# A change to a kernel

A Trainium2 kernel in raw Bass. Each change is traced through the code before it is run; then its result is given, and at the end why.

## The inputs

From the reference program:

~~~python
D_MODEL = 1024
BATCH = 1
SEQ = 512
DEPTH = 1
EPS = 1e-6
ATTN_GROUPS = ((128, 1), (512, 4), (2048, 16))
N_GROUPS = 3
HEADS_PER_GROUP = 8
HEAD_DIM = 64
ATTN_WIDTH = HEADS_PER_GROUP * HEAD_DIM
N_ATTN_HEADS = N_GROUPS * HEADS_PER_GROUP
ATTN_QKV_COLS = N_GROUPS * 3 * ATTN_WIDTH
NUM_BUCKETS = 32
REL_MAX_DISTANCE = 1024
NEG_INF = -1e30
HG_HEADS = 8
HG_DK = D_MODEL // HG_HEADS
HG_DV = D_MODEL // HG_HEADS
HG_WIDTH = HG_HEADS * HG_DV
HG_CHUNK = 32
SPLIT_SIZES = (ATTN_QKV_COLS, ATTN_WIDTH, HG_WIDTH, HG_WIDTH, HG_WIDTH, HG_WIDTH, HG_WIDTH, D_MODEL, D_MODEL)
IN_COLS = ATTN_QKV_COLS + ATTN_WIDTH + 5 * HG_WIDTH + 2 * D_MODEL
DEPTH_2 = 2
GRID_W = 64
CTX_LEN = 256
ROPE_BASE = 10000.0
Q_BLOCK = 128
MLA_HEADS = D_MODEL // 128
MLA_NOPE = 64
MLA_ROPE = 32
MLA_QK = MLA_NOPE + MLA_ROPE
MLA_V = 64
Q_LORA = 3 * D_MODEL // 8
KV_LORA = D_MODEL // 4
MLA_IN = Q_LORA + KV_LORA + MLA_ROPE
CONV_CH = D_MODEL // 2
CONV_K = 31
EVEN_IN = MLA_IN + 2 * CONV_CH
def setup_inputs(seed=0):
    out = dict(first_inputs(seed))
    for name, value in second_inputs(seed + 1).items():
        if name != "x":
            out[name + "_2"] = value
    return out
def setup_inputs(seed=0):
    import zlib
    import numpy as np
    out = dict(_drawn_inputs(seed))
    spreads = {}
    factors = {'norm_w': 3.387,
     'q_norm_w': 8.0,
     'k_norm_w': 8.0,
     'rel_bias': 3.243,
     'lb_fwd': 2.718,
     'lb_bwd': 2.696,
     'hg_norm_w': 6.39,
     'ada_b_2': 3.071,
     'norm1_g_2': 4.514,
     'norm2_g_2': 3.748,
     'mla_q_norm_2': 8.0,
     'mla_w_uq_2': 3.321,
     'mla_kv_norm_2': 8.0,
     'mla_q_g_2': 8.0,
     'mla_k_g_2': 8.0,
     'cv_dw_b_2': 8.0,
     'cv_ln_g_2': 6.342,
     'cv_ln_b_2': 27.902,
     'rw_w2_2': 7.208,
     'rw_a2_2': 3.444,
     'rw_k_k_2': 200.0,
     'rw_k_a_2': 30.043,
     'rw_r_k_2': 3.926,
     'rw_gn_g_2': 64.0,
     'rw_gn_b_2': 200.0,
     'na_q_g_2': 21.482,
     'na_k_g_2': 22.069,
     'na_rpb_2': 25.338,
     'rw_a0_2': 3.941}
    for name, (base, spread) in spreads.items():
        noise = np.random.default_rng([zlib.crc32(name.encode()), seed]).standard_normal(out[name].shape)
        drawn = base * np.exp(spread * noise) if base else spread * noise
        out[name] = jnp.asarray(drawn.astype(out[name].dtype))
    for name, factor in factors.items():
        out[name] = (out[name] * factor).astype(out[name].dtype)
    return out
~~~

## The kernel

This version passes the check below. Parts that the changes do not touch are left out, as marked.

~~~python
from contextlib import ExitStack, contextmanager
import math
import numpy as np
import concourse.bass as bass
from concourse import mybir
F32 = mybir.dt.float32
I32 = mybir.dt.int32
U32 = mybir.dt.uint32
ALU = mybir.AluOpType
ACT = mybir.ActivationFunctionType
AX = mybir.AxisListType
P = 128
# ... lines 13 to 40 left out
OFF_ZGA = OFF_GB + D
OFF_ZGB = OFF_ZGA + D
MH, NOPE, ROPE, MV = 8, 64, 32, 64
MQK = NOPE + ROPE
QL, KVL = 3 * D // 8, D // 4
MLA_IN = QL + KVL + ROPE
CONV_CH, CONV_K = D // 2, 31
GRID_W = 64
RH, RN = 8, 64
RD = RH * RN
LORA = 64
RW_IN = 3 * RD + 4 * LORA + 128
NA_H, NA_D, WIN_H, WIN_W = 8, 64, 8, 16
NE = 16
CAP_X = 2 * SEQ // NE
CAP_C = 2 * CTX // NE
class Signal:
    def __init__(self, nc, name):
        self.sem = nc.alloc_semaphore(name)
        self.n = 0
    def one(self):
        self.n += 1
        return 1
    def sixteen(self):
        self.n += 16
        return 16
class Core:
    def __init__(self, nc, banks, side="left"):
        self.nc = nc
        self.side = side
        self.step = Signal(nc, f"step_done_{side}")
        self.landed = Signal(nc, f"data_landed_{side}")
        self.stored = Signal(nc, f"data_stored_{side}")
        self.filled = Signal(nc, f"bank_filled_{side}")
        self.emptied_v = Signal(nc, f"bank_emptied_by_vector_{side}")
        self.emptied_s = Signal(nc, f"bank_emptied_by_scalar_{side}")
        self.link_v = Signal(nc, f"vector_link_{side}")
        self.weights = [Signal(nc, f"weights_landed_{i}_{side}") for i in range(2)]
        self.other = None
        self.ident = None
        self.slot_free = [0, 0]
        self.chunk = 0
        self.ring = None
        self.bank = banks
        self.emptied_by = []
        self.names = 0
    def settle(self, eng):
        eng.wait_ge(self.step.sem, self.step.n)
        eng.wait_ge(self.landed.sem, self.landed.n)
        eng.wait_ge(self.stored.sem, self.stored.n)
        eng.wait_ge(self.filled.sem, self.filled.n)
        eng.wait_ge(self.emptied_v.sem, self.emptied_v.n)
        eng.wait_ge(self.emptied_s.sem, self.emptied_s.n)
    def load(self, dst, src):
        q = self.nc.sync
        q.wait_ge(self.step.sem, self.step.n)
        q.wait_ge(self.stored.sem, self.stored.n)
        q.wait_ge(self.filled.sem, self.filled.n)
        q.wait_ge(self.emptied_v.sem, self.emptied_v.n)
        q.wait_ge(self.emptied_s.sem, self.emptied_s.n)
        q.dma_start(dst, src, allow_slow_non_contiguous=True).then_inc(self.landed.sem, self.landed.sixteen())
    def store(self, dst, src):
        q = self.nc.sync
        q.wait_ge(self.step.sem, self.step.n)
        q.wait_ge(self.landed.sem, self.landed.n)
        q.wait_ge(self.emptied_v.sem, self.emptied_v.n)
        q.wait_ge(self.emptied_s.sem, self.emptied_s.n)
        q.dma_start(dst, src, allow_slow_non_contiguous=True).then_inc(self.stored.sem, self.stored.sixteen())
    @contextmanager
    def scope(self):
        with ExitStack() as es:
            def sb(name, shape, dt=F32, side=None):
                self.names += 1
                return es.enter_context(self.nc.sbuf_tensor(f"{name}_{self.side[0]}{self.names}", list(shape), dt,
                                                            side=side or self.side))
            yield sb
    def begin(self, banks):
        self.settle(self.nc.tensor)
        self.bank = banks
        self.emptied_by = []
# ... lines 121 to 127 stand in the diff
        yield other
        for eng in (nc.sync, nc.tensor, nc.vector, nc.scalar):
            other.settle(eng)
        self.begin(banks)
    @contextmanager
    def weight_ring(self, width, kt=KT):
        with self.scope() as sb:
            had = self.ring
            self.ring = [sb("weights", [P, kt, width]) for _ in range(2)]
            self.settle(self.nc.sync)
            yield
            self.ring = had
def weave(*lines):
    lines = list(lines)
    while lines:
        lines = [line for line in lines if next(line, 0)]
def linked(eng, sig, ins):
    ins.then_inc(sig.sem, sig.one())
    eng.wait_ge(sig.sem, sig.n)
def bc(ap, n):
    return bass.AP(ap.tensor, ap.offset, [list(x) for x in ap.ap] + [[0, n]])
def mid(ap, n):
    a = [list(x) for x in ap.ap]
    return bass.AP(ap.tensor, ap.offset, [a[0], [0, n]] + a[1:])
def dram(ap, offset, pattern):
    return bass.AP(ap.tensor, ap.offset + offset, [list(x) for x in pattern])
def load_rows(core, dst, src, offset, n):
    core.load(dst, dram(src, offset, [[0, P], [1, n]]))
def load_columns(core, dst, src, offset, tiles):
    core.load(dst, dram(src, offset, [[1, P], [P, tiles]]))
def products(core, n, fill, take, who=None, chunks=0, load=None, last_of=None, first_of=None, ready=False, early=()):
    who = who or (lambda i: "v")
    nc = core.nc
    sp, pe, dve, act = nc.sync, nc.tensor, nc.vector, nc.scalar
    f0, g0 = core.filled.n, len(core.emptied_by)
    v, s = core.emptied_v.n, core.emptied_s.n
    for i in range(n):
        if who(i) == "v":
            v += 1
            core.emptied_by.append((core.emptied_v.sem, v))
        else:
            s += 1
            core.emptied_by.append((core.emptied_s.sem, s))
    nb = len(core.bank)
    arrived = {}
    for c, (slot, sem, count) in enumerate(early):
        arrived[first_of(c)] = (sem, count)
        core.slot_free[slot] = f0 + last_of(c) + 1
    for c in range(len(early), chunks):
        slot = core.chunk % 2
        if core.slot_free[slot]:
            sp.wait_ge(core.filled.sem, core.slot_free[slot])
        for ins in load(sp, c, core.ring[slot]):
            ins.then_inc(core.weights[slot].sem, core.weights[slot].sixteen())
        arrived[first_of(c)] = (core.weights[slot].sem, core.weights[slot].n)
        core.slot_free[slot] = f0 + last_of(c) + 1
        core.chunk += 1
    if not ready:
        core.settle(pe)
    if any(who(i) == "v" for i in range(n)):
        core.settle(dve)
    if any(who(i) == "s" for i in range(n)):
        core.settle(act)
    for i in range(n):
        if i in arrived:
            pe.wait_ge(*arrived[i])
        if g0 + i >= nb:
            pe.wait_ge(*core.emptied_by[g0 + i - nb])
        fill(pe, i, core.bank[(g0 + i) % nb]).then_inc(core.filled.sem, core.filled.one())
    for i in range(n):
        if who(i) == "v":
            dve.wait_ge(core.filled.sem, f0 + i + 1)
            take(dve, i, core.bank[(g0 + i) % nb]).then_inc(core.emptied_v.sem, core.emptied_v.one())
    for i in range(n):
        if who(i) == "s":
            act.wait_ge(core.filled.sem, f0 + i + 1)
            take(act, i, core.bank[(g0 + i) % nb]).then_inc(core.emptied_s.sem, core.emptied_s.one())
def products_together(core, groups, fill, take):
    pe, dve = core.nc.tensor, core.nc.vector
    nb, g0, f0 = len(core.bank), len(core.emptied_by), core.filled.n
# ... lines 208 to 236 left out
    sp, width = core.nc.sync, core.ring[0].shape[2]
# ... lines 238 to 247 left out
def dense(core, xT, kt, tokens, w, c0, ncols, take, transposed=False, who=None, width=512, ready=True, tiles=None,
          early=()):
# ... lines 250 to 289 left out
def transposes(core, jobs, ident, who=None):
# ... lines 291 to 307 left out
def rstd_of(core, ss, n, eps):
    dve, act = core.nc.vector, core.nc.scalar
    step, landed, stored = core.step, core.landed, core.stored
# ... lines 311 to 323 left out
def rms_tokens(core, x, out, nt, n, ss, eps=EPS):
# ... lines 325 to 334 left out
def rms_heads_by_stages(core, x, heads, n, gain, scale=1.0):
    dve, act = core.nc.vector, core.nc.scalar
    step, landed, stored = core.step, core.landed, core.stored
# ... lines 338 to 362 left out
def rms_heads(core, x, heads, n, gain, scale=1.0):
    for _ in rms_heads_by_stages(core, x, heads, n, gain, scale):
        pass
def softmax_rows(core, s, rows, n, neg_max, den):
    dve, act = core.nc.vector, core.nc.scalar
    step, landed, stored = core.step, core.landed, core.stored
# ... lines 369 to 490 left out
def first_attention(core, I, C, X, x_landed, hT, ya, scratch):
    nc = core.nc
    dve, act = nc.vector, nc.scalar
    step, landed, stored = core.step, core.landed, core.stored
    NQ = NT * AH
    PAIRS = AH // 2
    with core.scope() as lasting:
# ... lines 498 to 501 left out
        with core.scope() as sb:
# ... lines 503 to 531 left out
            def bias_tiles():
                sp = nc.sync
                sp.wait_ge(stored.sem, stored.n)
# ... lines 535 to 712 left out
    for eng in (pe, dve, act):
# ... lines 714 to 727 left out
    for eng in (pe, dve, act, nc.sync):
# ... lines 729 to 832 left out
def gated_recurrence(core, I, C, hT, oT, spare):
# ... lines 834 to 839 left out
    with core.scope() as sb:
# ... lines 841 to 847 left out
        with core.weight_ring(256):
# ... lines 849 to 860 left out
            for d in range(2):
# ... lines 862 to 864 left out
                for h0 in range(0, HH, HB):
                    with core.scope() as sb2:
# ... lines 867 to 890 left out
                        dve.tensor_tensor(qt[:, :, :], qT[:, h0:h0 + HB, :], cum[:, :, :], ALU.mult) \
                            .then_inc(step.sem, step.one())
                        scaled = step.n
                        products(core, NT, fill, lambda e, t, bank: e.activation(ks[:, t, :], bank[:, :], ACT.Exp),
                                 lambda i: "s", ready=True)
                        yield True
                        pe.wait_ge(step.sem, scaled)
                        def fill(pe, i, bank):
                            for t in range(NT):
                                ins = pe.matmul(bank[:, t * P:t * P + P], kt[:, i, t * P:t * P + P],
                                                qt[:, i, t * P:t * P + P], start=True, stop=True)
                            return ins
                        def take(e, i, bank):
                            linked(e, core.link_v, e.memset(kt[:, i, :], 0.0))
                            return e.copy_predicated(kt[:, i, :].rearrange("p (t n) -> p t n", t=NT),
                                                     mid(lower[:, d, :], NT),
                                                     bank[:, :].rearrange("p (t n) -> p t n", t=NT))
                        products(core, HB, fill, take, ready=True)
                        core.settle(dve)
                        dve.tensor_tensor(ks[:, :, :], ks[:, :, :], k[:, :, hc:hc + HB * P], ALU.mult) \
                            .then_inc(step.sem, step.one())
                        yield True
                        core.settle(pe)
                        o_bank, kv_bank = core.bank[0:HB], core.bank[HB:HB + 2]
                        for i in range(HB):
                            for t in range(NT):
                                pe.matmul(o_bank[i][:, t * P:t * P + P], v[:, t, hc + i * P:hc + i * P + P],
                                          kt[:, i, t * P:t * P + P], start=t == 0, stop=False)
                        at = state_done.n, kv_filled.n, inter_done.n
                        def kv(i):
                            c = order[i]
                            r = slice((c % 4) * CH, (c % 4) * CH + CH)
                            if i >= 2:
                                pe.wait_ge(state_done.sem, at[0] + i - 1)
                            for hh in range(HB):
                                ins = pe.matmul(kv_bank[i % 2][:, hh * P:hh * P + P], ks[r, c // 4, hh * P:hh * P + P],
                                                v[r, c // 4, hc + hh * P:hc + hh * P + P], start=True, stop=True)
                            ins.then_inc(kv_filled.sem, kv_filled.one())
                        def update(i):
                            c, old, new = order[i], state[:, i % 2, :], state[:, (i + 1) % 2, :]
                            dve.wait_ge(kv_filled.sem, at[1] + i + 1)
                            if i == 0:
                                dve.tensor_copy(new, kv_bank[0][:, :]).then_inc(state_done.sem, state_done.one())
                                return
                            dve.wait_ge(state_done.sem, at[0] + i)
                            if i >= 2:
                                dve.wait_ge(inter_done.sem, at[2] + i - 1)
                            for hh in range(HB):
                                s = slice(hh * P, hh * P + P)
                                ins = dve.scalar_tensor_tensor(
                                    out=new[:, s], in0=old[:, s], scalar=cum[:, hh, c * CH + edge:c * CH + edge + 1],
                                    in1=kv_bank[i % 2][:, s], op0=ALU.mult, op1=ALU.add)
                            ins.then_inc(state_done.sem, state_done.one())
                        def inter(i):
                            c = order[i]
                            pe.wait_ge(state_done.sem, at[0] + i)
                            for hh in range(HB):
                                ins = pe.matmul(o_bank[hh][:, c * CH:c * CH + CH], state[:, i % 2, hh * P:hh * P + P],
                                                qt[:, hh, c * CH:c * CH + CH], start=False, stop=i == NCH - 1)
                            ins.then_inc(inter_done.sem, inter_done.one())
                        kv(0)
                        kv(1)
                        core.settle(dve)
                        update(0)
                        for i in range(1, NCH):
                            if i + 1 < NCH - 1:
                                kv(i + 1)
                            inter(i)
                            if i < NCH - 1:
                                update(i)
                            if i % 2:
                                yield True
                        dve.wait_ge(inter_done.sem, inter_done.n)
                        for i in range(HB):
                            dst, src = oT[:, h0 + i, :], o_bank[i][:, :]
                            if d == 0:
                                ins = dve.tensor_copy(dst, src)
                            else:
                                ins = dve.tensor_tensor(dst, dst, src, ALU.add)
                        ins.then_inc(step.sem, step.one())
# ... lines 971 to 977 stand in the diff
    bank = core.bank[1]
    core.settle(sp)
    core.settle(pe)
    core.settle(act)
    at = copied.n
    chunks = [(j, off, c) for j, off in enumerate((OFF_GB, OFF_ZGB, OFF_ZGA)) for c in range(0, D, W)]
    n = 0
    for j, off, c in chunks:
        if n:
            sp.wait_ge(summed.sem, n)
        weight_load(w[:, :, :], I["w_in"], KT, off + c, W)(sp).then_inc(landed.sem, landed.sixteen())
        for s in range(0, W, P):
            for half in range(2):
                yield True
                if half == 0:
                    pe.wait_ge(landed.sem, landed.n)
                    if n:
                        pe.wait_ge(copied.sem, at + n)
                for k in range(half * DEEP, half * DEEP + DEEP):
                    ins = pe.matmul(bank[:, :], w[:, k, s:s + P], hT[:, k, :], start=k == 0, stop=k == KT - 1)
            ins.then_inc(summed.sem, summed.one())
            n += 1
            act.wait_ge(summed.sem, n)
            if n > 1:
                act.wait_ge(stored.sem, 16 * (n - 1))
# ... lines 1003 to 1009 stand in the diff
    step, landed, stored = core.step, core.landed, core.stored
    with core.scope() as sb:
        hT = sb("hT", [P, KT, SEQ])
        with core.scope() as sb2:
            ya = sb2("attention_out", [P, NT, D])
            first_attention(core, I, C, X, x_landed, hT, ya, scratch)
            core.store(spill, ya[:, :, :].rearrange("p t (a n) -> p (t a) n", n=SEQ))
        core.load(C["ones"][:, :, :], I["ones"].rearrange("d s t -> s d t"))
        with core.scope() as sb2:
            oT = sb2("recurrentT", [P, HH, SEQ])
            with core.beside(6) as other, other.scope() as beside:
                w, rows = beside("gate_weights", [P, KT, 2 * P]), beside("gate_rows", [P, SEQ])
                weave(gated_recurrence(core, I, C, hT, oT, X[:, NT:NX, :].rearrange("p t (a b) -> p (t a) b", b=HB * P)),
                      gate_products(other, I, hT, w, rows, gates), modulation(other, I, C, mod_dram))
            branches_merged(core, I, C, X, oT, spill, gates)
def branches_merged(core, I, C, X, oT, spill, gates):
    nc = core.nc
    sp, pe, dve, act = nc.sync, nc.tensor, nc.vector, nc.scalar
    step, landed = core.step, core.landed
    with core.weight_ring(512), core.scope() as sb:
        sq = sb("squares", [P, HH, SEQ])
        gb, za, zb, ya, yb = (sb(name, [P, KT, SEQ]) for name in (
            "gateT", "attention_gateT", "recurrence_gateT", "attention_outT", "merged_outT"))
        w = sb("gain", [P, 1])
        one_of = sb("one_column_of_ones", [P, 2 * HH - 1])
        spread = sb("head_to_partitions", [HH, HH, P])
        rstd = sb("one_by_root", [HH, SEQ])
        gb_landed, zb_landed, za_landed, ya_landed, context_landed = (Signal(nc, f"{n}_landed") for n in (
            "recurrent_gate", "recurrence_merge_gate", "attention_merge_gate", "attention_branch", "context_rows"))
        squared, summed, shifted, rooted, gated, opened = (Signal(nc, n) for n in (
            "recurrence_squared", "heads_summed", "statistic_shifted", "statistic_rooted", "gate_ready",
            "merge_gate_ready"))
        load_columns(core, w[:, :], I["hg_norm_w"], 0, 1)
        width = core.ring[0].shape[2]
        slot = core.chunk % 2
        early = []
        sp.dma_start(gb[:, :, :], gates[0]).then_inc(gb_landed.sem, gb_landed.sixteen())
        for c in range(2):
            if c == 1:
                for dst, src, signal in ((zb, gates[1], zb_landed), (za, gates[2], za_landed),
                                         (ya, spill, ya_landed)):
                    sp.dma_start(dst[:, :, :], src).then_inc(signal.sem, signal.sixteen())
            arrived = core.weights[(slot + c) % 2]
            weight_load(core.ring[(slot + c) % 2][:, :HH, :], I["w_proj_b"], HH, c * width, width)(sp) \
                .then_inc(arrived.sem, arrived.sixteen())
            early.append(((slot + c) % 2, arrived.sem, arrived.n))
            core.chunk += 1
        sp.dma_start(X[:, NT:NX, :], I["ctx_2"][0].rearrange("(t p) d -> p t d", p=P)) \
            .then_inc(context_landed.sem, context_landed.sixteen())
        core.settle(act)
        core.settle(dve)
        core.settle(pe)
        dve.memset(one_of[:, :], 0.0).then_inc(core.link_v.sem, core.link_v.one())
        dve.wait_ge(core.link_v.sem, core.link_v.n)
        dve.memset(one_of[:, HH - 1:HH], 1.0).then_inc(shifted.sem, shifted.one())
        dve.tensor_copy(spread[:, :, :], bc(C["ident"][:HH, :HH], P)).then_inc(shifted.sem, shifted.one())
        half = HH // 2
        for a in range(0, HH, half):
            act.activation(sq[:, a:a + half, :], oT[:, a:a + half, :], ACT.Square).then_inc(squared.sem, squared.one())
        bank = core.bank[len(core.emptied_by) % len(core.bank)]
        pe.wait_ge(shifted.sem, 2)
        if len(core.emptied_by) >= len(core.bank):
            pe.wait_ge(*core.emptied_by[-len(core.bank)])
        core.emptied_by.append((shifted.sem, 3))
        for h in range(HH):
            if h % half == 0:
                pe.wait_ge(squared.sem, h // half + 1)
            ins = pe.matmul(bank[:HH, :], one_of[:, HH - 1 - h:2 * HH - 1 - h], sq[:, h, :], start=h == 0, stop=h == HH - 1)
        ins.then_inc(summed.sem, summed.one())
        dve.wait_ge(summed.sem, 1)
        dve.tensor_scalar(rstd[:, :], bank[:HH, :], 1.0 / HDK, EPS, ALU.mult, ALU.add).then_inc(shifted.sem, shifted.one())
        act.wait_ge(shifted.sem, 3)
        act.activation(rstd[:, :], rstd[:, :], ACT.Sqrt).then_inc(rooted.sem, rooted.one())
        act.wait_ge(gb_landed.sem, gb_landed.n)
        act.activation(gb[:, :, :], gb[:, :, :], ACT.Silu).then_inc(gated.sem, gated.one())
        dve.wait_ge(rooted.sem, 1)
        dve.reciprocal(rstd[:, :], rstd[:, :]).then_inc(shifted.sem, shifted.one())
        pe.wait_ge(shifted.sem, 4)
        dve.wait_ge(landed.sem, landed.n)
        def take(e, h, bank):
            linked(e, core.link_v, e.scalar_tensor_tensor(out=oT[:, h, :], in0=oT[:, h, :], scalar=w[:, 0:1],
                                                          in1=bank[:, :], op0=ALU.mult, op1=ALU.mult))
            if h == 0:
                e.wait_ge(gated.sem, 1)
            return e.tensor_tensor(oT[:, h, :], oT[:, h, :], gb[:, h, :], ALU.mult)
        products(core, HH, lambda pe, h, bank: pe.matmul(bank[:, :], spread[:, h, :], rstd[:, :], start=True, stop=True),
                 take, ready=True)
        for gate, signal in ((zb, zb_landed), (za, za_landed)):
            act.wait_ge(signal.sem, signal.n)
            act.activation(gate[:, :, :], gate[:, :, :], ACT.Sigmoid).then_inc(opened.sem, opened.one())
        pe.wait_ge(core.emptied_v.sem, core.emptied_v.n)
        def take(e, ct, t0, n, ps):
            if ct == 0:
                e.wait_ge(opened.sem, 2)
                e.wait_ge(ya_landed.sem, ya_landed.n)
            here = yb[:, ct, t0:t0 + n]
            linked(e, core.link_v, e.tensor_tensor(ya[:, ct, t0:t0 + n], ya[:, ct, t0:t0 + n], za[:, ct, t0:t0 + n], ALU.mult))
            linked(e, core.link_v, e.tensor_tensor(here, ps, zb[:, ct, t0:t0 + n], ALU.mult))
            return e.tensor_tensor(here, here, ya[:, ct, t0:t0 + n], ALU.add)
        dense(core, oT, HH, SEQ, I["w_proj_b"], 0, D, take, transposed=True, who=lambda i: "v", early=early)
        dense(core, yb, KT, SEQ, I["w_out"], 0, D,
              lambda e, tt, col, n, ps: e.tensor_tensor(X[:, tt, col:col + n], X[:, tt, col:col + n],
                                                        ps, ALU.add), who=lambda i: "v", ready=False)
        for eng in (act, dve):
            eng.wait_ge(context_landed.sem, context_landed.n)
SH1, SC1, G1, SH2, SC2, G2 = range(6)
# ... lines 1116 to 1122 stand in the diff
    per = MOD // W
    blocks = 2 * per
    with core.scope() as sb:
        rows = sb("conditions", [2 * KT, P])
        cT = sb("conditionsT", [P, 2 * KT])
        slot = sb("ada_weights", [P, W])
        mod = sb("bias_then_mod", [P, BANK])
        core.load(rows[0:KT, :], I["c_2"].rearrange("b (k p) -> (b k) p", p=P))
        core.load(rows[KT:2 * KT, :], I["c_ctx_2"].rearrange("(k p) -> k p", p=P))
        core.settle(act)
        act.activation(rows[:, :], rows[:, :], ACT.Silu).then_inc(step.sem, step.one())
        transposes(core, [(cT[:, :], [rows[:, :]])], C["ident"])
        cv = cT[:, :].rearrange("p (w k) -> p k w", w=2)
        core.settle(pe)
        core.settle(dve)
        core.settle(sp)
        bank = core.bank[0]
        at_e = emptied.n
        used = Signal(nc, "modulation_weights_used")
        biases = Signal(nc, "modulation_bias_landed")
        kept = Signal(nc, "modulation_kept")
        def load(i):
            block, k = i // KT, i % KT
            if i:
                sp.wait_ge(used.sem, i)
            sp.dma_start(slot[:, :], dram(I["ada_w_2"][block // per], k * P * MOD + block % per * W, [[MOD, P], [1, W]])) \
                .then_inc(landed.sem, landed.sixteen())
            if k == 0:
                if block:
                    sp.wait_ge(kept.sem, kept.n)
                for q in range(TILES):
                    sp.dma_start(mod[q * STRIP:q * STRIP + 2, :],
                                 dram(I["ada_b_2"], block * W + q * BANK, [[0, 2], [1, BANK]])) \
                        .then_inc(biases.sem, biases.sixteen())
        load(0)
        for i in range(blocks * KT):
            yield True
            block, k = i // KT, i % KT
            pe.wait_ge(landed.sem, landed.n)
            if block and k == 0:
                pe.wait_ge(emptied.sem, at_e + TILES * block)
            for q in range(TILES):
                ins = pe.matmul(bank[q * STRIP:q * STRIP + 2, :], cv[:, k, :], slot[:, q * BANK:q * BANK + BANK],
                                start=k == 0, stop=k == KT - 1)
            ins.then_inc(used.sem, used.one())
            if k == KT - 1:
                dve.wait_ge(used.sem, used.n)
                dve.wait_ge(biases.sem, 16 * TILES * (block + 1))
                for q in range(TILES):
                    mine = slice(q * STRIP, q * STRIP + 2)
                    dve.tensor_tensor(mod[mine, :], bank[mine, :], mod[mine, :], ALU.add) \
                        .then_inc(emptied.sem, emptied.one())
                sp.wait_ge(emptied.sem, at_e + TILES * (block + 1))
                for q in range(TILES):
                    sp.dma_start(mod_dram[block // per, :, block % per * W + q * BANK:block % per * W + (q + 1) * BANK],
                                 mod[q * STRIP:q * STRIP + 2, :]) \
# ... lines 1179 to 1185 stand in the diff
        core.load(rows[:, :], mod_dram[layer].rearrange("w (j p) -> (w j) p", p=P))
        transposes(core, [(cols, [rows[:, :]])], C["ident"])
def norm_scales(core, cols, norm_g, layer, sc, scale):
    dve = core.nc.vector
    step, landed, stored = core.step, core.landed, core.stored
    with core.scope() as sb:
        g = sb("norm_gain", [P, KT])
        load_columns(core, g[:, :], norm_g, layer * D, KT)
        core.settle(dve)
        dve.tensor_scalar(scale, cols[:, :, sc, :], 1.0, None, ALU.add).then_inc(step.sem, step.one())
        dve.wait_ge(step.sem, step.n)
        dve.tensor_tensor(scale, scale, mid(g[:, :], 2), ALU.mult).then_inc(step.sem, step.one())
def modulated(core, xn, hT, scale, cols, sh, ident, nx=NX, by_columns=False):
    jobs = []
    for k in range(KT):
        jobs.append((k, 0, 0, NT))
        if nx > NT:
            jobs.append((k, 1, NT, NX))
    def fill(pe, i, bank):
        k, w, a, b = jobs[i]
        for t in range(a, b):
            ins = pe.transpose(bank[:, (t - a) * P:(t - a) * P + P], xn[:, t, k * P:k * P + P], ident[:, :])
        return ins
    def take(eng, i, bank):
        k, w, a, b = jobs[i]
        dst, src = hT[:, k, a * P:b * P], bank[:, :(b - a) * P]
        if by_columns and w == 0:
            dst = dst.rearrange("p (c r) -> p r c", c=GRID_W)
            src = src.rearrange("p (r c) -> p r c", c=GRID_W)
        if eng is core.nc.scalar:
            return eng.activation(dst, src, ACT.Identity, bias=cols[:, w, sh, k:k + 1], scale=scale[:, w, k:k + 1])
        return eng.tensor_scalar(dst, src, scale[:, w, k:k + 1], cols[:, w, sh, k:k + 1], ALU.mult, ALU.add)
    products(core, len(jobs), fill, take, lambda i: "v" if i // (2 if nx > NT else 1) % 2 == 0 else "s")
def gated_output(core, catT, w, X, mod_dram, layer, tokens, ss):
    dve, act = core.nc.vector, core.nc.scalar
    step, link = core.step, core.link_v
    nt = tokens // P
    with core.scope() as sb:
        y = sb("mixed", [P, 2, BANK])
        g = sb("gate_rows", [P, 2, D])
        junk = sb("squares", [P, D])
        for which in range(2):
            load_rows(core, g[:, which, :], mod_dram, (layer * 2 + which) * MOD + G1 * D, D)
        base, turn = core.emptied_v.n, 0
        def take(e, tt, col, n, ps):
            nonlocal turn
            here, turn = y[:, turn % 2, :n], turn + 1
            linked(e, link, e.tensor_tensor(here, ps, g[:, tt // NT, col:col + n], ALU.mult))
            return e.tensor_tensor(X[:, tt, col:col + n], X[:, tt, col:col + n], here, ALU.add)
        core.settle(act)
        dense(core, catT, KT, tokens, w, 0, D, take, who=lambda i: "v", ready=False)
        for t in range(nt):
            act.wait_ge(core.emptied_v.sem, base + (D // BANK - 1) * nt + t + 1)
            act.activation(junk[:, :], X[:, t], ACT.Square, accum_out=ss[:, t:t + 1]).then_inc(step.sem, step.one())
            act.wait_ge(step.sem, step.n)
def route(core, I, C, X, layer, nx, cols, sel_dram, xs, normed, ahead, ss):
    nc = core.nc
    dve, act = nc.vector, nc.scalar
    step, landed, stored = core.step, core.landed, core.stored
    parts = [(0, 0, NT, CAP_X)] + ([(1, NT, NX, CAP_C)] if nx > NT else [])
    with core.scope() as sb:
        xn = sb("normed", [P, nx, D])
        scale = sb("scale", [P, 2, KT])
        rms_tokens(core, X, xn, nx, D, ss[:, 0:nx])
        for w, a, b, _ in parts:
            core.store(normed[w].rearrange("(t p) d -> p t d", p=P), xn[:, a:b, :])
        norm_scales(core, cols, I["norm2_g_2"], layer, SC2, scale[:, :, :])
        logits = sb("affinity", [P, nx, NE])
        with core.scope() as sb2:
            hT = sb2("hT", [P, KT, nx * P])
            router = sb2("router", [P, KT, NE])
            core.load(router[:, :, :], I["moe_router_2"][layer].rearrange("(k p) e -> p k e", p=P))
            modulated(core, xn, hT, scale, cols, SH2, C["ident"], nx)
            def fill(pe, t, bank):
                for k in range(KT):
                    ins = pe.matmul(bank[:, :NE], hT[:, k, t * P:t * P + P], router[:, k, :],
                                    start=k == 0, stop=k == KT - 1)
                return ins
            products(core, nx, fill, lambda e, t, bank: e.tensor_copy(logits[:, t, :], bank[:, :NE]))
        ahead()
# ... lines 1266 to 1348 left out
    plan, uses, after = [], 0, {}
# ... lines 1350 to 1530 left out
    S = CAP_X
# ... lines 1532 to 1669 left out
        for eng in (nc.sync, nc.vector):
# ... lines 1671 to 1680 left out
        sem = [Signal(nc, f"expert_weights_{layer}_{r}") for r in range(SLOTS)]
# ... lines 1682 to 1784 left out
        for eng in (pe, dve):
# ... lines 1786 to 1819 left out
def rope(core, sb, x, tables):
    dve = core.nc.vector
    step, landed, stored = core.step, core.landed, core.stored
# ... lines 1823 to 1836 left out
def attend(core, sb, name, units, width, per_head=0, head=None):
# ... lines 1838 to 1947 left out
    for eng in (pe, dve, act):
# ... lines 1949 to 1960 left out
    for eng in (pe, dve, act, nc.sync):
# ... lines 1962 to 2042 left out
def latent_attention(core, I, C, um, outT, convolution):
    nc = core.nc
    dve, act = nc.vector, nc.scalar
    step, landed, stored = core.step, core.landed, core.stored
# ... lines 2047 to 2191 left out
        products(core, len(spans), fill, take, ready=True)
# ... lines 2193 to 2225 left out
def rwkv_direction(core, d, C, U, kkT, vnat, ups, cols, consts, mats, Y):
    nc = core.nc
    dve, act = nc.vector, nc.scalar
    step, landed, stored = core.step, core.landed, core.stored
# ... lines 2230 to 2232 left out
    L, Wc, Wx, Wi, A, kf, bn, kn, S, edge, B, Q, R, Lo, N2, two = mats
# ... lines 2234 to 2445 left out
def rwkv(core, I, C, U, kkT, vnat, col, consts, room, Y, Y_b):
    nc = core.nc
    dve, act = nc.vector, nc.scalar
    step, landed, stored = core.step, core.landed, core.stored
# ... lines 2450 to 2509 left out
    sp, dve, act = nc.sync, nc.vector, nc.scalar
# ... lines 2511 to 2649 left out
def program(nc, I, out):
    core = Core(nc, [nc.alloc_psum_tensor(f"bank{i}", [P, BANK], F32) for i in range(8)])
    core.other = Core(nc, [], "right")
# ... lines 2653 to 2667 left out
    core.ident = ident
# ... lines 2669 to 2675 left out
    nc.sync.wait_ge(core.stored.sem, core.stored.n)
# ... lines 2677 to 2686 left out
    arrays, I = {}, {}
# ... lines 2688 to 2693 left out
        I[name] = nc.dram_tensor(f"in_{name}", a.shape, mybir.dt.from_np(a.dtype), kind="ExternalInput").ap()
# ... lines 2695 to 2698 left out
~~~

## The check

Each version is built for the chip and then run in the instruction-level simulator with its race detector on. The run must end, and the outputs must be finite and agree with the reference within bounds. A version can fail by a data race, a semaphore race, a deadlock, NaN or inf, wrong values, a read of memory that it has not written, or a refusal by the build. The simulator fills memory that was never written with NaN and refuses most reads of bytes that still belong to an earlier tile.

## Change 1, to the kernel above

~~~diff
--- before.py
+++ after.py
@@ -121,7 +121,7 @@
     @contextmanager
     def beside(self, own=4):
         nc, other, banks = self.nc, self.other, self.bank
-        for eng in (nc.sync, nc.vector, nc.scalar):
+        for eng in (nc.sync, nc.vector, nc.scalar, nc.gpsimd):
             self.settle(eng)
         self.begin(banks[:own])
         other.begin(banks[own:])
@@ -971,7 +971,7 @@
                         core.begin(core.bank)
 def gate_products(core, I, hT, w, out, kept):
     nc = core.nc
-    sp, pe, act = nc.sync, nc.tensor, nc.scalar
+    sp, pe, act = nc.gpsimd, nc.tensor, nc.scalar
     landed, copied = core.weights[1], core.emptied_s
     summed, stored = Signal(nc, "gate_summed"), Signal(nc, "gate_stored")
     W, DEEP = 2 * P, KT // 2
@@ -1003,7 +1003,7 @@
             act.copy(out[:, :], bank[:, :]).then_inc(copied.sem, copied.one())
             sp.wait_ge(copied.sem, at + n)
             sp.dma_start(kept[j][:, (c + s) // P, :], out[:, :]).then_inc(stored.sem, stored.sixteen())
-    sp.wait_ge(stored.sem, stored.n)
+    nc.sync.wait_ge(stored.sem, stored.n)
 def first_block(core, I, C, X, x_landed, scratch, spill, gates, mod_dram):
     nc = core.nc
     sp, dve, act = nc.sync, nc.vector, nc.scalar
@@ -1116,7 +1116,7 @@
 MOD = 6 * D
 def modulation(core, I, C, mod_dram):
     nc = core.nc
-    sp, pe, dve, act = nc.sync, nc.tensor, nc.vector, nc.scalar
+    sp, pe, dve, act = nc.gpsimd, nc.tensor, nc.vector, nc.scalar
     step, emptied, landed = core.step, core.emptied_v, core.weights[0]
     TILES, STRIP = 4, P // 4
     W = TILES * BANK
@@ -1179,7 +1179,7 @@
                         .then_inc(kept.sem, kept.sixteen())
             if i + 1 < blocks * KT:
                 load(i + 1)
-        sp.wait_ge(kept.sem, kept.n)
+        nc.sync.wait_ge(kept.sem, kept.n)
 def modulation_columns(core, C, mod_dram, layer, cols):
     with core.scope() as sb:
         rows = sb("mod_rows", [2 * 6 * KT, P])
~~~

### Trace

1. The hunks, in order.
 - `beside`: adds `nc.gpsimd` to the engines that settle on `self`'s six counters.
 - `gate_products`: `sp` becomes `nc.gpsimd`. Its `settle`, loads into `w`, stores from `out`, and waits on `summed` and `copied` move queue.
 - End of `gate_products`: the last wait on `stored` goes to `nc.sync`.
 - `modulation`: `sp` becomes `nc.gpsimd`. Loads of `slot`, bias loads into `mod` and stores to `mod_dram` move.
 - End of `modulation`: the last wait on `kept` goes to `nc.sync`.

2. Hunk 1: could the added settle hang or be ambiguous? It waits for counts already issued in program order, so it needs nothing later. Sync, vector and scalar settle there too, and `self.begin` settles tensor, so later increments follow the old totals. It also orders gpsimd after the left core's uses of memory.

3. Hunk 2: is the right side's older memory safe for gpsimd to overwrite? `w` and `rows` come from `other.scope()`. `core.settle(sp)`, with `core` being `other`, puts gpsimd behind `other`'s step, landed, stored, filled and both emptied counters. An earlier landing on `other.weights` through `products` is covered as well: tensor waited on it before the matmul that raised `filled`.

4. First gate trips. With n=0, gpsimd loads `w` and raises `weights[1]` by 16; tensor waits for that value. Strip 0: `summed`=1, act copies, `copied`=at+1, gpsimd stores, `stored`=16. Strip 1: tensor waits for at+1, and act waits `stored` ≥ 16 before rewriting `out`. For the next chunk n=2, and gpsimd waits `summed` ≥ 2 before replacing `w`. One load and one store at most are in flight per semaphore, so no partial count is borrowed. The last trip has 3 offsets × 4 chunks × 2 strips = 24 stores, so the last value is 384.

5. Hunk 3: who orders the `gates` writes before their reads? `branches_merged` reads on sync: `sp.dma_start(gb[:, :, :], gates[0])`. Sync has passed `nc.sync.wait_ge(stored.sem, stored.n)`, at 384. This wait did not go to gpsimd with the others.

6. Hunk 4, prologue. `core.load(rows...)` remains on sync with its `landed` signal; act settles on it. Gpsimd settles after the transposes. `other.emptied_s` has no gate copy yet in this first round of `weave`, so that wait has one meaning.

7. `modulation` loop: KT=8, W=2048, per=3, blocks=6, 48 trips. i=0: slot load raises `weights[0]` by 16 and four bias DMAs bring `biases` to 64. Trip 0 raises `used` to 1; `load(1)` waits for it before overwriting `slot`. Trip 7: dve waits `used`=8 and `biases`=64, raises `emptied` by four; gpsimd waits, then issues four stores, `kept`=64. `load(8)` waits `kept` ≥ 64 before the bias overwrites `mod`. Trip 47 ends at `kept`=384. Waits on shared semaphores are always on full totals.

8. Could two generators on one gpsimd queue deadlock? They shared one sync queue in the same program order before; every wait names work emitted earlier. Sync now carries fewer waits mid-weave. Do recurrence loads lean on the removed ones? `products` guards its ring slot with `sp.wait_ge(core.filled.sem, core.slot_free[slot])`, and `weight_ring` settles sync. Other sync work in 834 to 890 is left out.

9. Legality of the software queue. These are plain fp32 copies between DRAM and SBUF with no transpose, which the Trainium skill's DMA page allows from GpSimd. A 256-column weight load of 8 runs on 128 partitions is about 1024 descriptors, modest against the carveout. All 16 engines post there, so an increment of 16 is right even for the two-partition bias copies. PSUM is never touched by gpsimd.

10. Exit: gpsimd is absent from `for eng in (nc.sync, nc.tensor, nc.vector, nc.scalar)`. Does freed right memory race with `gb` and its neighbours? The chain from tensor reading `w` runs through `summed`, act, `copied`, gpsimd and `stored` to sync. `slot` reads reach dve by `used`, then sync by `emptied`; `mod` store reads are closed by `kept`. `load_columns` also waits on the left counters. `mod_dram` readers via `core.load` are on sync, behind `kept`. Vector, scalar and tensor get no direct wait on the last stores, but in `branches_merged` sync's `load_columns` raises `landed` after both final waits, and all three settle on it.

11. No fault was found. The riskiest access is sync's read of `gates` and `mod_dram` written from another queue; the two `nc.sync.wait_ge` lines close it. A pass is forecast, with hidden later gpsimd use as the doubt.

Verdict before the run: it passes the check (chance of passing: 84 in 100).

### Result

The version passed the check. It also gave the right result on a Trainium2 chip.

## Why change 1 passed

A near version failed with a data race:

~~~text
RaceCondition: Single-core race (core 0)
WRITE(squares_l22) without proper synchronization with prior op WRITE(gate_weights_r1) that updates weights_landed_1_right to 16, but this WRITE only waited on weights_landed_1_right >= 0. The prior op is SDMA packets on SWDGE queue 0 (qPoolDynamic) engines 0,1,2,3,4,5,6,7,8,9,10,11,12,13,14,15 (#0 on engine 0).
[cut]
~~~

From that version to this one:

~~~diff
--- before.py
+++ after.py
@@ -122,5 +122,5 @@
     def beside(self, own=4):
         nc, other, banks = self.nc, self.other, self.bank
-        for eng in (nc.sync, nc.vector, nc.scalar):
+        for eng in (nc.sync, nc.vector, nc.scalar, nc.gpsimd):
             self.settle(eng)
         self.begin(banks[:own])
~~~

The riskiest access is the first load of `gate_weights` on its new queue. `w` belongs to `other.scope()`, on the right side, but its bytes can overlap left-side buffers of work already issued.

`gate_products` opens with `core.settle(sp)`, where `core` is `other`. `gate_weights_r1` is the first right-side name, and `gate_products` reaches its first load before `modulation` issues anything. That settle therefore waits on right counters still at 0 and holds nothing back. The first weight load has no further wait, because `if n:` skips `summed`.

What holds it is `for eng in (nc.sync, nc.vector, nc.scalar, nc.gpsimd)`: `self.settle(eng)` puts the queue behind the left core's six counters. Before the change the load ran on `nc.sync`, which was already in that list.

The near version differs only by that name. Its message pairs the pool-queue write of `gate_weights_r1` with a write of `squares_l22` that waited for nothing on `weights_landed_1_right`. Likely `squares_l22` is a buffer of `first_attention`, whose allocations are not printed: the unheld load ran ahead into bytes still in use. The deciding rule comes from the code and the message: a queue is not ordered by the waits of other engines alone.

The trace in hindsight. The forecast was right. Step 2 decided it, with "orders gpsimd after the left core's uses of memory".

The recounts agree: 24 gate stores give 384, 48 trips and 6 blocks of four stores give `kept` 384, and four bias loads give 64.

Step 3 asked only about the right side's older memory, and the counters it cites stand at 0 then. Step 11 named the reads of `gates` and `mod_dram` as riskiest, while the near run broke on the first load.

Step 9's "modest against the carveout" was a judgement, and step 7 used `BANK` as 512 from a left-out line. The result settles the doubt over later gpsimd use and the queue's capacity for this kernel, in the simulator and on the chip.

To carry over. When DMAs move to a queue that has so far been idle, check that this queue waits for the earlier users of the destination bytes, and read the values of the counters it waits on: a settle on a fresh core's zero counters orders nothing.
